# A change to a kernel

A Trainium2 kernel in Tile. Each change is traced through the code before it is run; then its result is given, and at the end why.

## The inputs

From the reference program:

~~~python
D_MODEL = 1024
BATCH = 1
SEQ = 1024
DEPTH = 1
DEC_BATCH = 1
DEC_SEQ = 2048
PAST_LEN = 128
GRID_W = 64
NA_HEADS = 8
NA_HEAD_DIM = 64
NA_WIDTH = NA_HEADS * NA_HEAD_DIM
WIN_R = 8
WIN_C = 16
Q_BLOCK_C = 16
K_BLOCK_C = 32
DN_HEADS = 4
DN_HEAD_DIM = 128
DN_WIDTH = DN_HEADS * DN_HEAD_DIM
CONV_K = 5
CHUNK = 64
N_DIR = 2
EPS = 1e-6
PROJ_SIZES = (3 * NA_WIDTH, NA_WIDTH, 3 * DN_WIDTH, DN_WIDTH, N_DIR * DN_HEADS, N_DIR * DN_HEADS, D_MODEL, D_MODEL)
D_IN = 3 * NA_WIDTH + NA_WIDTH + 3 * DN_WIDTH + DN_WIDTH + 2 * N_DIR * DN_HEADS + 2 * D_MODEL
kernel_name = "hybrid_natten_gdn_encoder"
_drawn_inputs = setup_inputs
def setup_inputs(seed: int = 0) -> dict:
    key = jax.random.key(seed)
    ks = jax.random.split(key, 14)
    nrm = jax.random.normal
    x_prompt = nrm(ks[0], (BATCH, SEQ, D_MODEL), jnp.float32)
    x_sample = nrm(ks[1], (DEC_BATCH, DEC_SEQ, D_MODEL), jnp.float32)
    norm_g = 1.0 + 0.02 * nrm(ks[2], (DEPTH, D_MODEL), jnp.float32)
    w_in = nrm(ks[3], (DEPTH, D_MODEL, D_IN), jnp.float32) * D_MODEL ** -0.5
    attn_q_norm_g = 1.0 + 0.02 * nrm(ks[4], (DEPTH, NA_HEAD_DIM), jnp.float32)
    attn_k_norm_g = 1.0 + 0.02 * nrm(ks[5], (DEPTH, NA_HEAD_DIM), jnp.float32)
    attn_rpb = 0.02 * nrm(ks[6], (DEPTH, NA_HEADS, 2 * WIN_R - 1, 2 * WIN_C - 1), jnp.float32)
    dn_conv_w = nrm(ks[7], (DEPTH, CONV_K, 3 * DN_WIDTH), jnp.float32) * CONV_K ** -0.5
    dn_a_log = jnp.log(jax.random.uniform(ks[8], (DEPTH, N_DIR, DN_HEADS), jnp.float32, minval=1.0, maxval=16.0))
    dt = jnp.exp(jax.random.uniform(ks[9], (DEPTH, N_DIR, DN_HEADS), jnp.float32,
                                    minval=math.log(1e-3), maxval=math.log(1e-1)))
    dn_dt_bias = dt + jnp.log(-jnp.expm1(-dt))
    dn_norm_g = 1.0 + 0.02 * nrm(ks[10], (DEPTH, DN_HEAD_DIM), jnp.float32)
    w_branch_a = nrm(ks[11], (DEPTH, NA_WIDTH, D_MODEL), jnp.float32) * NA_WIDTH ** -0.5
    w_branch_b = nrm(ks[12], (DEPTH, DN_WIDTH, D_MODEL), jnp.float32) * DN_WIDTH ** -0.5
    w_out = nrm(ks[13], (DEPTH, D_MODEL, D_MODEL), jnp.float32) * D_MODEL ** -0.5
    return {"x_prompt": x_prompt, "x_sample": x_sample, "norm_g": norm_g, "w_in": w_in,
            "attn_q_norm_g": attn_q_norm_g, "attn_k_norm_g": attn_k_norm_g, "attn_rpb": attn_rpb,
            "dn_conv_w": dn_conv_w, "dn_a_log": dn_a_log, "dn_dt_bias": dn_dt_bias, "dn_norm_g": dn_norm_g,
            "w_branch_a": w_branch_a, "w_branch_b": w_branch_b, "w_out": w_out}
def setup_inputs(seed=0):
    import zlib
    import numpy as np
    out = dict(_drawn_inputs(seed))
    spreads = {}
    factors = {'norm_g': 5.43,
     'attn_q_norm_g': 8.0,
     'attn_k_norm_g': 8.0,
     'attn_rpb': 112.337,
     'dn_norm_g': 23.926}
    for name, (base, spread) in spreads.items():
        noise = np.random.default_rng([zlib.crc32(name.encode()), seed]).standard_normal(out[name].shape)
        drawn = base * np.exp(spread * noise) if base else spread * noise
        out[name] = __import__('jax').numpy.asarray(drawn.astype(out[name].dtype))
    for name, factor in factors.items():
        out[name] = (out[name] * factor).astype(out[name].dtype)
    return out
~~~

## The kernel

This version passes the check below. Parts that the changes do not touch are left out, as marked.

~~~python
from contextlib import ExitStack
import numpy as np
import concourse.bass as bass
import concourse.tile as tile
from concourse import bass_isa, mybir
F32 = mybir.dt.float32
F16 = mybir.dt.float16
BF16 = mybir.dt.bfloat16
I32 = mybir.dt.int32
AF = mybir.ActivationFunctionType
ALU = mybir.AluOpType
AX = mybir.AxisListType
PSUM = bass.MemoryType.PSUM
DRAM = bass.MemoryType.DRAM
MUL, ADD, SUB, MAX, MIN = ALU.mult, ALU.add, ALU.subtract, ALU.max, ALU.min
D = 1024
# ... lines 17 to 19 left out
BLK = 512
NB = 6
QA, KA, VA, ZA, QB, KB, VB, ZB, BA, GA, GB = 0, 512, 1024, 1536, 2048, 2560, 3072, 3584, 4096, 4112, 5136
# ... lines 23 to 34 left out
def emit(nc, tc, x_prompt, x_sample, norm_g, w_in, attn_q_norm_g, attn_k_norm_g, attn_rpb, dn_conv_w, dn_a_log,
         dn_dt_bias, dn_norm_g, w_branch_a, w_branch_b, w_out, cst, y_prompt, y_sample):
    class Pinned:
        def __init__(self, eng, on=False):
            self.eng, self.on, self.last, self.cost = eng, on, None, 0.0
        def pin(self, on):
            self.on, self.last = on, None
        def __getattr__(self, name):
            f = getattr(self.eng, name)
            def call(*a, **k):
                i = f(*a, **k)
                if name == "transpose":
                    self.cost += 1.0
# ... lines 48 to 53 stand in the diff
                                          mybir.DependencyInfo(mybir.DependencyClass.NoSync, mybir.DependencyReason.DATA),
                                          reason="order")
                    self.last = i
                return i
            return call
    V, S, G, T, SY = (Pinned(e) for e in (nc.vector, nc.scalar, nc.gpsimd, nc.tensor, nc.sync))
# ... lines 60 to 72 left out
    ident = cp.tile([128, 128], F32, name="ident")
    SY.dma_start(ident, cst[:, 0:128])
    pg = cp.tile([128, 1], F32, name="pg")
    def pow2(m, p, s, k, V=V):
        V.tensor_scalar_max(m, m, 1e-30)
        V.tensor_scalar(p.bitcast(I32), m.bitcast(I32), 0x7F800000, None, op0=ALU.bitwise_and)
        V.tensor_scalar(s.bitcast(I32), p.bitcast(I32), -1.0, float((254 + k) << 23), op0=MUL, op1=ADD)
# ... lines 80 to 83 left out
    def allmax(sm, m2, m, ps):
        n = m.shape[1]
        for a in range(0, n, ps[2]):
            c = min(ps[2], n - a)
            pm = ps[0].tile([128, ps[2], 128], F32, name="pm", tag=ps[1])
            for i in range(c):
                T.transpose(pm[:, i], m[:, a + i:a + i + 1].to_broadcast([128, 128]), ident)
            V.tensor_reduce(m2[:, a:a + c], pm[:, 0:c], axis=AX.X, op=MAX)
    def amax(m, t):
        V.tensor_reduce(m, t.rearrange("p k c -> p (k c)"), axis=AX.X, op=MAX, apply_absolute_value=True)
    def whl(hi, lo, st, s):
        S.activation(hi, st, AF.Identity, scale=s)
        V.scalar_tensor_tensor(lo, in0=st, scalar=s, in1=hi, op0=MUL, op1=SUB)
    def gemm(ps, whi, wlo, hh, hl, kt=8, c0=0, c1=128, t0=0, t1=512):
# ... lines 98 to 101 left out
    HB = BLK // 2
    hdr = [dr.tile([128, 2, 2, 8, HB], F16, name=f"hdr{b}") for b in range(NB)]
    obd = [dr.tile([512, BLK], F32, name=f"obd{b}") for b in range(NB)]
    zad = [dr.tile([512, BLK], F32, name=f"zad{b}") for b in range(NB)]
    szd = [dr.tile([512, BLK], F32, name=f"szd{b}") for b in range(NB)]
    gtd = [dr.tile([16, 128, HB], F32, name=f"gtd{i}") for i in range(2 * NB)]
    blk_src = [x_sample[0, BLK * b:BLK * b + BLK, :] for b in range(4)] + \
              [x_prompt[0, BLK * b:BLK * b + BLK, :] for b in range(2)]
    stk = []
    def opn(*a, **k):
        q, t = pool(*a, **k)
        stk.append(q)
        return t
    abp = cp.tile([128, 8], F32, name="abp")
    pab, po_, sab, so_ = (abp[:, i:i + 1] for i in range(4))
    wt0 = dr.tile([128, 6 * 1024], F16, name="wt0")
    ud = dr.tile([48, 120, 32], F32, name="ud")
# ... lines 119 to 125 stand in the diff
        slot = opn("slot", bufs=SLOTS)
        wk = opn("wk", bufs=2)
        ps_tr = opn("ps_tr", bufs=2, space=PSUM)
# ... lines 129 to 132 left out
        TR = (ps_tr, "tr", 4)
        sn = 0
        later, mids, ends_ = {}, [], []
        gens = {c: [] for c in "SOIFHW"}
        def at(n, f, *a):
            later.setdefault(sn + n, []).append((f, a))
        def end(f, *a):
            ends_.append((f, a))
        def mid(f, *a):
# ... lines 142 to 151 stand in the diff
                        else:
                            x[0] = sn + (r or 1)
        def fill(u):
            while T.cost < u:
                if not next(filler, 0):
# ... lines 157 to 163 stand in the diff
            advance("S")
# ... lines 165 to 179 stand in the diff
            def __init__(self, kind, i, c, h=0):
                self.kind, self.i, self.c, self.h, self.left, self.w, self.w_, self.half = kind, i, c, h, 12, None, None, 0
        GT = [(GA, GB)[i % 2] + 128 * (i // 2) for i in range(16)]
        gtile = iter([Tile("g", i, c) for i, c in enumerate(GT)])
        OFF = (0, 0, 0, 0, 3, 5, 7, 9)
        streams = [[Tile("r", i, c + 128 * h, h) for h in range(4)] for i, c in ((1, KB), (0, QB), (2, VB))]
# ... lines 186 to 190 left out
        NT = len(tiles)
        for n, t in enumerate(tiles):
            t.n = n
        wsc, wfc = (dcp.tile([128, NT + 5], F32, name=n) for n in ("wsc", "wfc"))
        wm2 = dcp.tile([128, NT + 20, 2], F32, name="wm2")
        WD = 1
# ... lines 197 to 206 stand in the diff
        Q64 = dcp.tile([128, 4, 64], F32, name="Q64")
        G.memset(ones, 1.0)
        G.memset(wm2, 0.0)
        G.memset(Q64, 0.0)
# ... lines 211 to 213 left out
        def small():
            cwr = wk.tile([60, 128], F32, name="cwr", tag="gr", bufs=1)
            SY.dma_start(cwr, dn_conv_w[0].rearrange("t (g p) -> (t g) p", p=128))
            SY.dma_start(mask_, cst[:, 128:384])
# ... lines 218 to 223 stand in the diff
            V.tensor_scalar_mul(cw, cw_ps[:, :60], 2.0)
# ... lines 225 to 265 stand in the diff
                    yield
                t = half_tiles()
                b, j = divmod(n, 2)
                for i in range(2):
# ... lines 270 to 276 stand in the diff
                at(1, SY.dma_start, hdr[b][:, 1, j], t[1])
        def cols(c, n=128):
            return win[:, c:c + n].rearrange("(k p) c -> p k c", p=128)
        def factors(a, b, ts):
            n = b - a
# ... lines 282 to 288 stand in the diff
                if t.kind == "z":
                    f = wfc[:, t.n:t.n + 1]
# ... lines 291 to 296 stand in the diff
        def staged(src, k):
            n = src.shape[0] // 256
            st = wk.tile([128, n, src.shape[1]], F32, name="wst", tag="xt", bufs=2)
            SY.dma_start(st, src[128 * n * k:128 * n * k + 128 * n].rearrange("(k p) c -> p k c", p=128))
            return st
        def maximum(src, n, k):
            st = staged(src, k)
# ... lines 304 to 306 left out
        def split_tile(t, old, k):
            st = staged(win[:, t.c:t.c + 128], k)
# ... lines 309 to 313 left out
            s, ks = wsc[:, t.n:t.n + 1], slice(4 * k, 4 * k + 4)
            S.activation(t.w_[:, 0, ks], st, AF.Identity, scale=s)
            yield
            V.scalar_tensor_tensor(t.w_[:, 1, ks], in0=st, scalar=s, in1=t.w_[:, 0, ks], op0=MUL, op1=SUB)
            t.half += 1
            if t.half == 2:
# ... lines 320 to 338 stand in the diff
            gq2, gk2 = sm.tile([128, 1], F32, name="gq2", bufs=1), sm.tile([128, 1], F32, name="gk2", bufs=1)
            for j in range(2):
                SY.dma_start(gq2[64 * j:64 * j + 64], attn_q_norm_g[0].rearrange("(p o) -> p o", o=1))
                SY.dma_start(gk2[64 * j:64 * j + 64], attn_k_norm_g[0].rearrange("(p o) -> p o", o=1))
            rp = wk.tile([120, 64], F32, name="rp", tag="gr", bufs=1)
            rp, ng = rp[:, 0:31], rp[:, 32:64]
            SY.dma_start(rp, attn_rpb[0].rearrange("h r c -> (h r) c"))
            G.memset(ng, NEG)
# ... lines 347 to 356 left out
            for ct in range(3):
                SY.dma_start(ud[16 * ct:16 * ct + 16].rearrange("i r k -> r i k"), ng[:, None, :].to_broadcast([120, 16, 32]))
            yield 3
            for ct, off in enumerate((0, -8, -16)):
                for ci in range(16):
                    w0 = (max(ci - 8, 0), ci, min(8 + ci, 16))[ct]
                    d0 = w0 + off - ci + 15
# ... lines 364 to 370 stand in the diff
                maxed[k] += 1
            extra = [v[0][:, 256 * i:256 * i + 256] for v in (w_branch_a, w_branch_b) for i in range(4)]
# ... lines 373 to 392 stand in the diff
                    for s in streams[4:]:
                        for _ in range(2):
                            if extra:
# ... lines 396 to 401 stand in the diff
                yield
            m1 = sm.tile([128, 2], F32, name="am1", bufs=1)
            V.tensor_reduce(m1[:, 0:1], wm2[:, NT + 1:NT + 9], axis=AX.XY, op=MAX)
            V.tensor_reduce(m1[:, 1:2], wm2[:, NT + 9:NT + 17], axis=AX.XY, op=MAX)
            m3 = sm.tile([128, 3], F32, name="am4", bufs=1)
            V.tensor_reduce(m3, wm2[:, NT + 17:NT + 20], axis=AX.X, op=MAX)
            yield
            m2 = sm.tile([128, 2], F32, name="am2", bufs=1)
# ... lines 410 to 412 left out
            m2 = sm.tile([128, 3], F32, name="am3", bufs=1)
# ... lines 414 to 416 left out
            for j, c in enumerate((QA, KA, VA)):
# ... lines 418 to 420 left out
                sts = [staged(win[:, c:c + 128], i) for i in range(2)]
                yield 2
                for i, st in enumerate(sts):
                    whl(wt[:, 0, 4 * i:4 * i + 4], wt[:, 1, 4 * i:4 * i + 4], st, s3[:, j:j + 1])
                yield 2
# ... lines 426 to 432 stand in the diff
                t = ps_mm.tile([128, 2, HB], F32, name="pp", tag="mm")
                banks.extend((t[:, 1], t[:, 0]))
            return banks.pop()
        def full(*f):
            zs.append(f)
            if not banks:
                for f in zs:
                    f[0](*f[1:])
                zs.clear()
# ... lines 442 to 456 left out
        def evacuate(t, n, pp):
            b, j = divmod(n, 2)
            f = wfc[:, t.n:t.n + 1]
            if t.kind == "r":
                if j == 0:
                    raws[t.h, b, t.i] = wk.tile([128, BLK + 4], F32, name=f"raw{t.i}")
# ... lines 463 to 476 stand in the diff
            for c in range(2):
                cs = slice(128 * c, 128 * c + 128)
                for k in range(8):
                    T.matmul(pb[:, c, :], hj[0][:, k, cs], wba[0][:, k, :], start=(k == 0), stop=False)
                    T.matmul(pb[:, c, :], hj[0][:, k, cs], wba[1][:, k, :], start=False, stop=False)
                    T.matmul(pb[:, c, :], hj[1][:, k, cs], wba[0][:, k, :], start=False, stop=(k == 7))
            def read():
                c = 4 * (n // 2 % 2) + 2 * (n % 2)
                S.activation(ba[:, c:c + 2, :], pb, AF.Identity, scale=fba)
                if n % 4 == 3:
# ... lines 487 to 517 stand in the diff
                        yield 1
                        T.matmul(pp, t.w[:, 0, k], hj[1][:, k], start=False, stop=False)
# ... lines 520 to 533 stand in the diff
            def tl(name, bufs=3):
                return wk.tile([128, 8, 8], F32, name=name, bufs=bufs)
# ... lines 536 to 538 left out
            S.activation(nbeta, be, AF.Tanh, scale=0.5)
# ... lines 540 to 588 left out
        class Conv:
            def __init__(self, raw, g, acc, tap, dst):
                self.raw, self.g, self.acc, self.tap, self.dst = raw, g, acc, tap, dst
            def rv(self, t):
                return self.raw[:, t:t + BLK].rearrange("p (c t) -> p c t", c=4)
            def w(self, t):
                return cw[:, 12 * t + self.g:12 * t + self.g + 1]
            def start(self):
                S.activation(self.acc, self.rv(0), AF.Identity, scale=self.w(0))
                S.activation(self.tap, self.rv(1), AF.Identity, scale=self.w(1))
                G.tensor_tensor(self.acc, self.acc, self.tap, op=ADD)
            def more(self, t):
                V.scalar_tensor_tensor(self.acc, in0=self.rv(t), scalar=self.w(t), in1=self.acc, op0=MUL, op1=ADD)
# ... lines 602 to 608 stand in the diff
            o.kh = slot.tile([128, 4, 128], F32, name="kh")
            o.V = slot.tile([128, 4, 128], F32, name="Vt")
            o.P = slot.tile([128, 2, 4, 128], F32, name="P")
            o.IT = slot.tile([128, 2, 4, 128], F32, name="IT")
            o.rq = slot.tile([128, 4], F32, name="rq", bufs=8)
            o.tb, o.bi, o.h, o.b, o.seen = tabs[b // 2], b % 2, h, b, [0, 0]
            o.d0 = 1 if b == 3 or b == 5 else 0
            obs[h, b] = o
            tb, bi, DT = o.tb, o.bi, o.IT
            sk, sv, qv = o.P[:, 0], o.P[:, 1], o.KQ[:, :, 1, :]
            rk, rqt, rv = (raws[h, b, i] for i in (1, 0, 2))
            ck = Conv(rk, 4 + h, sk, o.kh, sk)
            cq = Conv(rqt, h, o.V, qv, qv)
# ... lines 622 to 627 stand in the diff
                for d in range(2):
                    SY.dma_start(DT[:, d], tb.gd[4 * bi:4 * bi + 4, 4 * d + h, :][None, :, :].to_broadcast([128, 4, 128]))
                yield 2
                for d in range(2):
                    G.tensor_tensor(DT[:, d], DT[:, d], mask[:, d, None, :].to_broadcast([128, 4, 128]), op=ADD)
# ... lines 633 to 646 left out
            cq.start()
            yield
            ck.more(4)
            cq.more(2)
            yield
            ck.silu()
# ... lines 653 to 677 stand in the diff
            for c in range(4):
                T.transpose(pt[:, c, :], o.kh[:, c, :], ident)
            S.activation(o.KQ[:, :, 0, :], pt, AF.Copy)
            cv.more(4)
            S.activation(flat(rqt), qv, AF.Square)
            yield
            pn = ps_tr.tile([128, 4, 8], F32, name="pn", tag="tr")
# ... lines 685 to 694 stand in the diff
                T.transpose(pt[:, c, :], sv[:, c, :], ident)
            S.activation(o.V, pt, AF.Copy, scale=0.5)
            opstage[0] = 1
            yield
            while not dec:
# ... lines 700 to 722 left out
        opstage = [1]
# ... lines 724 to 726 left out
        def inverse(h, it):
# ... lines 728 to 730 left out
            X = wk.tile([128, 1056], F32, name="X", bufs=1)
# ... lines 732 to 818 left out
            for l in parts:
                for u in l:
                    for b in range(4):
                        if b % 2:
                            S.activation(u.E[sl(b), :, sl(b)], u.Pd[sl(b)], AF.Copy)
                        else:
# ... lines 825 to 847 stand in the diff
                    T.matmul(lv[B:B + 64, 0, c, :], u.E[A:A + 64, c, B:B + 64], Q64[A:A + 64, c, :], start=True, stop=True)
                V.tensor_copy(Z2[B:B + 64], lv[B:B + 64, 0])
            def level4(u, lv, Z2):
# ... lines 851 to 857 stand in the diff
                lv = ps_lv.tile([128, 4, 4, 32], F32, name="lv", tag="lv")
                for f in (level1, level2, level3, level4):
                    if f is level3:
                        lv = ps_lv.tile([128, 2, 4, 64], F32, name="lv2", tag="lv")
                        Z = Z2
                    f(l[0], lv, Z)
# ... lines 864 to 867 left out
        visits, live, chains = {}, set(), [0]
        SS = {}
        def chain(h, prompt, d):
# ... lines 871 to 875 left out
            for n, (b, c) in enumerate(cs):
# ... lines 877 to 881 left out
                P, IT = o.P[:, d], o.IT[:, d]
# ... lines 883 to 885 left out
                M = o.P[:, o.d0, c, :]
                pk = ps_sc.tile([128, 4, 128], F32, name="pk", tag="sc")
# ... lines 888 to 893 left out
                else:
                    S.activation(t, o.V[:, c, :], AF.Copy, scale=-1.0)
                yield
                T.matmul(pk[:, 0], P[:, c, :], t, start=True, stop=True)
                if not last_chunk:
                    vn2 = wk.tile([128, 128], F32, name="vn2", bufs=3)
# ... lines 900 to 910 stand in the diff
                T.matmul(pk[:, 3], IT[:, c, :], vn, start=True, stop=True)
                if first_chunk:
                    SS[key] = wk.tile([128, 128], F32, name=f"S{int(prompt)}{d}", bufs=1)
# ... lines 914 to 921 stand in the diff
                if o.seen == [15, 15]:
                    go("F", finish(o))
                yield
            chains[0] -= 1
        def finish(o):
            M = o.P[:, o.d0]
# ... lines 928 to 954 left out
        def launch():
            l = todo["half"]
            if l and rel.get(l[0] - 2, sn) < sn:
                n = l.pop(0)
                t = half_tiles()
                for i in range(2):
# ... lines 961 to 967 stand in the diff
                go("O", operands(*l.pop(0)))
            l = todo["inv"]
            if l and not invbusy[0] and opdone.get((l[0][0], 2 * l[0][1] + 1), sn) < sn:
                invbusy[0] = True
                go("I", inverse(*l.pop(0)))
            l = todo["sc"]
            if n_bias and len(rel) > 24:
                go("W", bias_table())
                n_bias.clear()
# ... lines 977 to 1005 stand in the diff
        go("W", weights(1))
        while 59 not in rel or any(todo.values()) or any(gens.values()) or later:
            step_slot()
        for e in (T, V, S, G, SY):
            e.pin(False)
# ... lines 1011 to 1014 left out
    TB = 256
# ... lines 1016 to 1018 left out
    XB = 3
# ... lines 1020 to 1023 left out
    nk = opn("nk", bufs=2)
    wk = opn("nwk", bufs=2)
    sm = opn("nsm", bufs=4)
# ... lines 1027 to 1068 left out
    def load_weights(n, src, hi, lo, done, s=None):
        def load():
            st = wk.tile([128, src.shape[0] // 128, src.shape[1]], F32, name="wst", tag="xt", bufs=XB)
# ... lines 1072 to 1082 left out
            pm = ps_Q.tile([128, 128], F32, name="pm", tag="Q")
# ... lines 1084 to 1086 left out
            m2 = sm.tile([128, 1], F32, name="wm2")
# ... lines 1088 to 1099 left out
        def done(j):
            def f(p):
                w.p[j] = p
                if j == 2:
                    pair_scales(w, VP)
            return f
# ... lines 1106 to 1109 left out
        hh, hl = H[b]
        ts = slice(128 * t, 128 * t + 128)
        pp = ps_mm.tile([128, 384], F32, name="ppn", tag="mm")
# ... lines 1113 to 1146 left out
        pt = ps_Q.tile([128, 2, 256], F32, name="pqk", tag="Q")
# ... lines 1148 to 1155 left out
            w.k[sq] = tuple(nk.tile([128, (2048, 1024)[sq]], F16, name=f"{n}{sq}", bufs=(1, 2)[sq]) for n in ("kh", "kl"))
        qh, ql = w.q[b]
        kh, kl = w.k[sq]
# ... lines 1159 to 1172 left out
        w, b, cb, hd = u.w, u.b, u.cb, u.hd
# ... lines 1174 to 1218 left out
        u.rs = sm.tile([128, 1], F32, name="rsn")
# ... lines 1220 to 1235 left out
        for cb in range(4):
            TP.transpose(pO.rearrange("p (r c) -> p r c", c=64)[:, :, 16 * cb:16 * cb + 16], u.Os[:, cb], ident)
        dst = lambda d: d[u.b][128 * u.w.hp:128 * u.w.hp + 128, :]
        ot = wk.tile([128, BLK], F32, name="otn", bufs=OTB)
        SY.dma_start(ot, dst(zad))
        def gate():
            VP.scalar_tensor_tensor(ot, in0=pO, scalar=u.w.fo, in1=ot, op0=MUL, op1=MUL)
            SY.dma_start(dst(oad), ot)
# ... lines 1244 to 1246 left out
        st = wk.tile([128, kt, src.shape[1]], F32, name="wst", tag="xt", bufs=bufs)
# ... lines 1248 to 1259 left out
    H = [None] * NB
    for b in (4, 5, 0, 1, 2, 3):
        H[b] = [(h1 if b > 3 else hr).tile([128, 8, BLK], F16, name=f"r{n}{b}", tag="h", bufs=4 if b > 3 else 8)
                for n in "hl"]
# ... lines 1264 to 1280 left out
    units, B, C, E, O, sn, done = [], [], [], [], [], 0, 0
    later = {}
    def at(n, eng, f, *a):
        later.setdefault((sn + n, eng), []).append((f, a))
# ... lines 1285 to 1288 left out
        for _ in range(n):
# ... lines 1290 to 1356 left out
        c.i, cs = i, slice(TB * (i % 2), TB * (i % 2) + TB)
# ... lines 1358 to 1362 left out
        c.th = [big(f"th{i}{j}", 2, 4, TB) for j in range(2)]
        for j in range(2):
            SY.dma_start(c.th[j].rearrange("p a k t -> p (a k) t"), gtd[i].rearrange("(e j) p t -> j p e t", j=2)[j])
        G.tensor_tensor(ob, ob, sz, op=MUL)
        m = sm.tile([128, 1], F32, name="om")
        V.tensor_reduce(m, x.rearrange("p a k t -> p (a k t)"), axis=AX.X, op=MAX, apply_absolute_value=True)
        m2 = sm.tile([128, 1], F32, name="om2")
        allmax(sm, m2, m, (ps_g, "g", 1))
        c.pp, s = sm.tile([128, 1], F32, name="opp"), sm.tile([128, 1], F32, name="osp")
# ... lines 1372 to 1396 left out
    wk = opn("pwk", bufs=2)
    sm = opn("psm", bufs=4)
    ps_o = opn("p_o", bufs=4, space=PSUM)
    XB = 4
# ... lines 1401 to 1403 left out
        cs = slice(128 * i, 128 * i + 128)
        split(w_out[0][:, cs], so_, woh[:, :, cs], wol[:, :, cs], XB)
    fab = pw.tile([128, 1], F32, name="fab")
    V.tensor_tensor(fab, pab, po_, op=MUL)
# ... lines 1408 to 1414 left out
        xs, ys, t0 = (x_sample[0], y_sample[0], TB * i) if i < 8 else (x_prompt[0], y_prompt[0], TB * (i - 8))
        fo = sm.tile([128, 1], F32, name="ofo")
        V.tensor_tensor(fo, c.pp, fab, op=MUL)
# ... lines 1418 to 1447 left out
    for n, shape in _OUTS:
# ... lines 1449 to 1453 left out
~~~

## The check

Each version is built for the chip and then run in the instruction-level simulator with its race detector on. The run must end, and the outputs must be finite and agree with the reference within bounds. A version can fail by a data race, a semaphore race, a deadlock, NaN or inf, wrong values, a read of memory that it has not written, or a refusal by the build. The simulator fills memory that was never written with NaN and refuses most reads of bytes that still belong to an earlier tile. Tile gives a tile its slot at its first write; tiles of one tag take their slots in the order in which the code first writes them, while other ready work may be reordered; a deadlock over slots is found when the kernel is built. The race detector takes semaphore waits and drains, with what follows from them, as order. Queue order serves between TensorE's matmuls and transposes, except in the row-tile case below; on another engine it does not order a compute instruction's write after an earlier compute instruction's read, whatever the distance. It also counts as data races, when nothing orders them, two engines on one PSUM bank and 32-partition quadrant, reads included; two matmuls from different row tiles of one tiling mode into one bank and quadrant; and two Pool instructions in which different Q7 cores both read or both write the same 16 partitions, the cores being counted from each operand's start partition. A wait on an engine's compute instruction covers its earlier compute instructions. Most reads of SBUF or PSUM bytes last written under another tensor's name are refused, padding included.

## Change 1, to the kernel above

~~~diff
--- before.py
+++ after.py
@@ -48,6 +48,8 @@
                 elif name == "matmul":
                     n = int(np.prod(a[2].shape[1:]))
                     self.cost += n / 256 if a[2].dtype == F16 else max(0.8, n / 48)
+                else:
+                    self.cost += 100 + max(int(np.prod(x.shape[1:])) for x in list(a) + list(k.values()) if hasattr(x, "shape"))
                 if self.on:
                     if self.last is not None:
                         tc.add_manual_dep(i.ins, self.last.ins.name,
@@ -119,7 +121,7 @@
     gg, pq, npq = (cp.tile([128, 1], F32, name=n) for n in ("gg", "pq", "npq"))
     zf = cp.tile([128, 8], F32, name="zf")
     def deltanet():
-        SLOTS, UNITS, FIRST, LAST = 7, 34.0, (0, 4), (3, 5)
+        SLOTS, UNITS, MOST, FIRST, LAST = 7, 34.0, 3000, (0, 4), (3, 5)
         sm = opn("sm", bufs=4)
         dcp = opn("dcp")
         wdp = opn("wdp", bufs=8)
@@ -142,10 +144,10 @@
             mids.append((f, a))
         def go(c, g):
             gens[c].append([sn, g])
-        def advance(cs):
+        def advance(cs, most=None):
             for c in cs:
                 for x in list(gens[c]):
-                    if x[0] <= sn:
+                    if x[0] <= sn and (most is None or max(V.cost, S.cost) < most):
                         r = next(x[1], "end")
                         if r == "end":
                             gens[c].remove(x)
@@ -157,7 +159,7 @@
                     return
         def step_slot():
             nonlocal sn
-            T.cost = 0.0
+            T.cost = V.cost = S.cost = 0.0
             for f, a in later.pop(sn, ()):
                 f(*a)
             launch()
@@ -165,15 +167,16 @@
             fill(0.25 * UNITS)
             advance("I")
             fill(0.5 * UNITS)
-            advance("O")
+            advance("WH")
+            advance("O", MOST)
             fill(0.75 * UNITS)
             for f, a in mids:
                 f(*a)
             mids.clear()
-            advance("FHW")
             for f, a in ends_:
                 f(*a)
             ends_.clear()
+            advance("F")
             fill(UNITS)
             sn += 1
         class Tile:
@@ -197,10 +200,6 @@
         c1 = dcp.tile([128, 8], F32, name="c1")
         gs, fba, dng, gm, dngz = c1[:, 0:1], c1[:, 1:2], c1[:, 2:3], c1[:, 3:4], c1[:, 4:8]
         grow = slot.tile([128, D], F32, name="grow", tag="KQ")
-        SY.dma_start(grow, norm_g.to_broadcast([128, D]))
-        V.tensor_reduce(gm, grow, axis=AX.X, op=MAX, apply_absolute_value=True)
-        pow2(gm, pg, gs, 0)
-        V.tensor_scalar(grow, grow, gs, 512.0, op0=MUL, op1=MUL)
         mask = dcp.tile([128, 2, 128], BF16, name="mask")
         mask_ = slot.tile([128, 256], F32, name="mask_", tag="IT")
         ones = dcp.tile([128, 8], F32, name="ones")
@@ -218,6 +217,7 @@
             SY.dma_start(dng, dn_norm_g[0].rearrange("(p o) -> p o", o=1))
             SY.dma_start(nal, dn_a_log.rearrange("o d h -> o (d h)").to_broadcast([128, 8]))
             SY.dma_start(dtb, dn_dt_bias.rearrange("o d h -> o (d h)").to_broadcast([128, 8]))
+            yield
             V.tensor_copy(mask.rearrange("p a b -> p (a b)"), mask_)
             cw_ps = ps_tr.tile([128, 512], F32, name="cw_ps", tag="tr")
             T.transpose(cw_ps[:, :60], cwr, ident[:60, :60])
@@ -225,41 +225,56 @@
             S.activation(nal, nal, AF.Exp)
             V.tensor_scalar_mul(nal, nal, -1.0)
         halves, rel = {}, {}
-        def normalised(src):
+        def load_x(g):
             xt = slot.tile([128, D], F32, name="xt", tag="IT")
-            SY.dma_start(xt, src)
-            yield 2
+            SY.dma_start(xt, blk_src[g // 4][128 * (g % 4):128 * (g % 4) + 128, :])
+            return xt
+        def rms(xt):
             jk = slot.tile([128, D], BF16, name="jk", tag="Vt")
             ss = sm.tile([128, 2], F32, name="ss")
             ss, rs = ss[:, 0:1], ss[:, 1:2]
             S.activation(jk, xt, AF.Square, accum_out=ss)
             G.tensor_scalar(ss, ss, 1.0 / D, EPS, op0=MUL, op1=ADD)
             G.tensor_tensor(rs, ss, mhalf, op=ALU.pow)
-            yield
+            G.tensor_scalar(rs, rs, gs, 512.0, op0=MUL, op1=MUL)
+            return rs
+        def normalise(xt, rs):
             V.scalar_tensor_tensor(xt, in0=xt, scalar=rs, in1=grow, op0=MUL, op1=MUL)
-            yield
-            return xt
-        def transposed(xt, hh, hl, t0):
+        def transposed(xt, hh, t0):
+            pts = []
             for half in range(2):
                 pt = ps_sc.tile([128, 4, 128], F32, name="pt", tag="sc")
                 for j in range(4):
                     k = 4 * half + j
                     T.transpose(pt[:, j, :], xt[:, 128 * k:128 * k + 128], ident)
+                pts.append(pt)
+                S.activation(hh[:, 4 * half:4 * half + 4, t0:t0 + 128], pt, AF.Copy)
+            return pts
+        def low_part(pts, hh, hl, t0):
+            for half, pt in enumerate(pts):
                 ks = slice(4 * half, 4 * half + 4)
-                S.activation(hh[:, ks, t0:t0 + 128], pt, AF.Copy)
                 V.tensor_tensor(hl[:, ks, t0:t0 + 128], pt, hh[:, ks, t0:t0 + 128], op=SUB)
         def half_tiles():
             return tuple(hp.tile([128, 8, HB], F16, name=n) for n in ("hh", "hl"))
         ahead = []
         def rows():
             def group(g):
-                xt = yield from normalised(blk_src[g // 4][128 * (g % 4):128 * (g % 4) + 128, :])
+                if x2:
+                    xt, rs = x2.pop(0)
+                else:
+                    xt = load_x(g)
+                    yield 2
+                    rs = rms(xt)
+                    yield
+                normalise(xt, rs)
+                yield
                 ahead.append((g, xt))
             for g in range(2, 24):
-                while len(gens["H"]) + len(ahead) > min(4, 6 - len(live)):
+                while len(gens["H"]) + len(ahead) + len(live) > 4:
                     yield
                 go("H", group(g))
-                yield
+                if g > 3:
+                    yield
         def rows_h():
             for n in range(1, 12):
                 while n > 1 and rel.get(n - 2, sn) >= sn:
@@ -270,7 +285,8 @@
                     while not ahead:
                         yield
                     g, xt = ahead.pop(0)
-                    transposed(xt, *t, 128 * i)
+                    pts = transposed(xt, t[0], 128 * i)
+                    at(1, low_part, pts, *t, 128 * i)
                     yield
                 halves[n] = t
                 at(1, SY.dma_start, hdr[b][:, 0, j], t[0])
@@ -282,7 +298,16 @@
             m3 = sm.tile([128, 3, 8], F32, name="wma", bufs=1)
             m, m2, p = (m3[:, i] for i in range(3))
             V.tensor_reduce(m[:, 0:n], wm2[:, a:b], axis=AX.X, op=MAX)
-            allmax(sm, m2[:, 0:n], m[:, 0:n], TR)
+            pms = []
+            for c in range(0, n, 4):
+                pm = ps_tr.tile([128, 4, 128], F32, name="pm", tag="tr")
+                for i in range(c, min(c + 4, n)):
+                    T.transpose(pm[:, i - c], m[:, i:i + 1].to_broadcast([128, 128]), ident)
+                pms.append(pm)
+            yield
+            for c, pm in zip(range(0, n, 4), pms):
+                k = min(4, n - c)
+                V.tensor_reduce(m2[:, c:c + k], pm[:, 0:k], axis=AX.X, op=MAX)
             pow2(m2[:, 0:n], p[:, 0:n], wsc[:, a:b], 14)
             V.tensor_scalar(wfc[:, a:b], p[:, 0:n], pg, 2.0 ** -24, op0=MUL, op1=MUL)
             for t in ts:
@@ -291,6 +316,9 @@
                     V.tensor_copy(zf[:, 4 * t.i + t.h:4 * t.i + t.h + 1], f)
                     if t.i == 0:
                         V.tensor_tensor(dngz[:, t.h:t.h + 1], dng, f, op=MUL)
+        def both(g):
+            for _ in g:
+                pass
         def two(t, st):
             t.w = wdp.tile([128, 2, 8, 128], F16, name="w")
             whl(t.w[:, 0], t.w[:, 1], st, wsc[:, t.n:t.n + 1])
@@ -320,19 +348,25 @@
                 t.w = t.w_
             yield
         wba = [dcp.tile([128, 8, 16], F16, name=f"wba{i}") for i in range(2)]
-        def first_weights(part, tag):
-            sts = []
-            for t in part:
-                st = slot.tile([128, 8, 128], F32, name="wst", tag=tag)
-                SY.dma_start(st, cols(t.c))
-                amax(wm2[:, t.n, 0:1], st)
-                sts.append(st)
-            return sts
+        def load_first(t, tag):
+            t.st = slot.tile([128, 8, 128], F32, name="wst", tag=tag)
+            SY.dma_start(t.st, cols(t.c))
+        def first_weights(ts):
+            for t in ts:
+                load_first(t, "KQ")
+                yield
+            for t in ts:
+                amax(wm2[:, t.n, 0:1], t.st)
+                yield
+            both(factors(ts[0].n, ts[-1].n + 1, ts))
+            yield
+            for t in ts:
+                two(t, t.st)
+                yield
+        sb = wk.tile([128, 8, 16], F32, name="sb", tag="raw1")
         def beta_weights():
-            sb = wk.tile([128, 8, 16], F32, name="sb", tag="raw1")
-            SY.dma_start(sb, cols(BA, 16))
             amax(wm2[:, NT, 0:1], sb)
-            factors(NT, NT + 1, ())
+            both(factors(NT, NT + 1, ()))
             V.tensor_scalar_mul(fba, wfc[:, NT:NT + 1], 2.0)
             whl(wba[0], wba[1], sb, wsc[:, NT:NT + 1])
         def bias_table():
@@ -364,7 +398,7 @@
                     SY.dma_start(ud[16 * ct + ci, :, w0:w0 + 16], rp[:, d0:d0 + 16])
                     if ci % 2:
                         yield
-        maxed = [0, 0]
+        maxed, facs = [0, 0], [0]
         def weights(k):
             def max_(*a):
                 yield from maximum(*a, k)
@@ -373,20 +407,18 @@
             extra += [w_out[0][:, 128 * i:128 * i + 128] for i in range(8)]
             extra += [win[:, c:c + 128] for c in (QA, KA, VA)]
             extra = list(enumerate(extra, NT + 1))
-            pt = lambda p: [s[p] for s in streams if len(s) > p]
-            n = 0
             for p in range(1, 5):
-                for t in pt(p):
+                ts = [s[p] for s in streams if len(s) > p]
+                for t in ts:
                     yield from max_(win[:, t.c:t.c + 128], t.n)
-                n += len(pt(p))
                 if k:
-                    while maxed[0] < n:
+                    while maxed[0] < maxed[1]:
                         yield
-                    ts = pt(p)
-                    a, b = ts[0].n, ts[-1].n + 1
-                    factors(a, b, ts)
+                    both(factors(ts[0].n, ts[-1].n + 1, ts))
+                    facs[0] = p
                     yield
-            for p in range(1, 5):
+                while facs[0] < p:
+                    yield
                 for s in streams[:4]:
                     yield from split_tile(s[p], s[p - 1], k)
                 if p < 4:
@@ -396,6 +428,9 @@
                                 i, src = extra.pop(0)
                                 yield from max_(src, i)
                         yield from split_tile(s[p], s[p - 1], k)
+                else:
+                    for i, src in extra:
+                        yield from max_(src, i)
             if not k:
                 return
             while maxed[0] < maxed[1]:
@@ -426,7 +461,7 @@
                 for a in range(2):
                     SY.dma_start(wt0[:, 1024 * (3 * a + j):1024 * (3 * a + j + 1)], wt[:, a].rearrange("p k c -> p (k c)"))
         raws, nraw, convdone = {}, {}, set()
-        banks, zs = [], []
+        banks, zs, zq = [], [], []
         ba = dcp.tile([128, 8, 16], F32, name="ba")
         def halfbank():
             if not banks:
@@ -463,14 +498,20 @@
                 S.activation(raws[t.h, b, t.i][:, 2 + HB * j:2 + HB * j + HB], pp, AF.Identity, scale=f)
                 at(1, edges, t.h, b, t.i, j)
                 return
+            while len(zq) > 1:
+                zq[0]()
             th = wk.tile([128, HB], F32, name="thz", bufs=3)
             S.activation(th, pp, AF.Tanh, scale=f)
             if t.kind == "g":
-                at(1, SY.dma_start, gtd[n][t.i], th)
+                SY.dma_start(gtd[n][t.i], th)
                 return
             def z():
+                if z not in zq:
+                    return
+                zq.remove(z)
                 V.scalar_tensor_tensor(th, in0=th, scalar=1.0, in1=pp, op0=ADD, op1=MUL)
-                at(1, SY.dma_start, (szd, zad)[t.i][b][128 * t.h:128 * t.h + 128, HB * j:HB * j + HB], th)
+                SY.dma_start((szd, zad)[t.i][b][128 * t.h:128 * t.h + 128, HB * j:HB * j + HB], th)
+            zq.append(z)
             at(1, z)
         def raw_tables(n, hj):
             pb = halfbank()[:, 0:32].rearrange("p (a b) -> p a b", a=2)
@@ -487,31 +528,38 @@
                     go("F", tables(n // 4))
             full(read)
         def products():
-            for n_ in range(60):
-                p, n = divmod(n_, 12)
-                b, j = divmod(n, 2)
-                while n_ not in halves:
+            work, nxt, tabled = [], 0, 0
+            while work or nxt < 60:
+                while len(work) < 2 and nxt in halves:
+                    act = []
+                    for s, off in zip(streams, OFF):
+                        i, r = divmod(nxt - off, 12)
+                        if nxt >= off and i < len(s):
+                            act.append((s[i], 12 - r))
+                    if nxt < 12:
+                        act.insert(0 if nxt % 2 else len(act), None)
+                    work.append((nxt, halves.pop(nxt), act))
+                    nxt += 1
+                def ok(n, x):
+                    if x is None:
+                        return n == tabled and len(tabs) >= n // 4
+                    t, left = x
+                    if t.w is None or t.left != left:
+                        return False
+                    q = 6 * t.h + n // 2 - 2
+                    return t.kind != "r" or n % 2 or q < 0 or (q, t.i) in convdone
+                x = next(((n_, hj, act, x) for n_, hj, act in work for x in act if ok(n_ % 12, x)), None)
+                if x is None:
                     yield 0
-                hj = halves.pop(n_)
-                act = []
-                for s, off in zip(streams, OFF):
-                    i = (n_ - off) // 12
-                    if n_ >= off and i < len(s):
-                        act.append(s[i])
-                if p == 0 and j:
-                    raw_tables(n, hj)
+                    continue
+                n_, hj, act, x = x
+                act.remove(x)
+                if x is None:
+                    raw_tables(n_, hj)
+                    tabled += 1
                     yield 1
-                while act:
-                    def ok(t):
-                        if t.w is None:
-                            return False
-                        q = 6 * t.h + b - 2
-                        return t.kind != "r" or j or q < 0 or q in convdone
-                    t = next((t for t in act if ok(t)), None)
-                    if t is None:
-                        yield 0
-                        continue
-                    act.remove(t)
+                else:
+                    t = x[0]
                     pp = halfbank()
                     for k in range(8):
                         T.matmul(pp, t.w[:, 0, k], hj[0][:, k], start=(k == 0), stop=False)
@@ -520,14 +568,11 @@
                         yield 1
                         T.matmul(pp, t.w[:, 1, k], hj[0][:, k], start=False, stop=(k == 7))
                         yield 1
-                    full(evacuate, t, n, pp)
                     t.left -= 1
-                if p == 0 and not j:
-                    while len(tabs) < n // 4:
-                        yield 0
-                    raw_tables(n, hj)
-                    yield 1
-                rel[n_] = sn
+                    full(evacuate, t, n_ % 12, pp)
+                if not act:
+                    work = [w for w in work if w[0] != n_]
+                    rel[n_] = sn
         tabs = []
         def tables(u):
             be, al = ba[:, :, 0:8], ba[:, :, 8:16]
@@ -602,7 +647,8 @@
             def silu(self):
                 th = self.rv(0)
                 S.activation(th, self.acc, AF.Tanh, scale=0.5)
-                end(V.scalar_tensor_tensor, self.dst, th, 1.0, self.acc, ADD, MUL)
+            def gate(self):
+                V.scalar_tensor_tensor(self.dst, self.rv(0), 1.0, self.acc, ADD, MUL)
         def operands(h, b):
             o = K()
             o.KQ = slot.tile([128, 4, 2, 128], F32, name="KQ")
@@ -622,6 +668,7 @@
             cv = Conv(rv, 8 + h, sv, o.KQ[:, :, 0, :], sv)
             flat = lambda r: r[:, 0:BLK].rearrange("p (c t) -> p c t", c=4)
             dec = []
+            done = lambda i: end(convdone.add, (6 * h + b, i))
             def decays():
                 while not hasattr(tb, "gd"):
                     yield
@@ -653,25 +700,25 @@
             cq.more(3)
             cv.start()
             yield
+            ck.gate()
+            cq.more(4)
+            yield
             ptk = ps_tr.tile([128, 4, 128], F32, name="ptk", tag="tr")
             for c in range(4):
                 T.transpose(ptk[:, c, :], sk[:, c, :], ident)
             nk = wk.tile([128, 4], F32, name="rqk", bufs=4)
             for c in range(4):
                 S.activation(flat(rk)[:, c], ptk[:, c, :], AF.Square, accum_out=nk[:, c:c + 1])
-            cq.more(4)
+            cq.silu()
             cv.more(2)
             def rsq(r, x):
                 V.tensor_scalar_add(r, x, 4 * EPS)
                 rpow(r, r, mhalf, 4)
             end(rsq, nk, nk)
-            yield
-            for c in range(4):
-                if c % 2:
-                    S.activation(o.kh[:, c, :], ptk[:, c, :], AF.Identity, scale=nk[:, c:c + 1])
-                else:
-                    V.tensor_scalar_mul(o.kh[:, c, :], ptk[:, c, :], nk[:, c:c + 1])
-            cq.silu()
+            done(1)
+            yield
+            V.tensor_tensor(o.kh, ptk, nk[:, :, None].to_broadcast([128, 4, 128]), op=MUL)
+            cq.gate()
             cv.more(3)
             yield
             pt = ps_tr.tile([128, 4, 128], F32, name="ptk2", tag="tr")
@@ -685,10 +732,13 @@
             for c in range(4):
                 T.matmul(pn[:, c, :], flat(rqt)[:, c, :], ones, start=True, stop=True)
             nq = wk.tile([128, 4], F32, name="rqk", bufs=4)
-            rsq(nq, pn[:, :, 0])
+            cv.silu()
+            end(rsq, nq, pn[:, :, 0])
+            done(0)
+            yield
             G.tensor_scalar(o.rq, nq, 128.0 ** -0.5, 1.0, op0=MUL, op1=MUL)
-            cv.silu()
-            end(convdone.add, 6 * h + b)
+            cv.gate()
+            done(2)
             yield
             pt = ps_tr.tile([128, 4, 128], F32, name="ptv", tag="tr")
             for c in range(4):
@@ -825,23 +875,24 @@
                             V.tensor_copy(u.E[sl(b), :, sl(b)], u.Pd[sl(b)])
             yield
             def level1(u, lv, Z):
-                for (a, b) in u.pairs:
-                    for c in range(4):
+                for c in range(4):
+                    for (a, b) in u.pairs:
                         mm32(lv[sl(b), 0, c, :], u.E[sl(a), c, sl(b)], u.Qd[sl(a), c, :], a, b)
                 for (a, b) in u.pairs:
                     S.activation(Z[sl(b)], lv[sl(b), 0], AF.Copy)
+                ca, cb = 32 * u.qa - u.A, 32 * u.qb - u.A
+                V.tensor_copy(Q64[sl(u.qa), :, ca:ca + 32], u.Qd[sl(u.qa)])
+                V.tensor_copy(Q64[sl(u.qb), :, cb:cb + 32], u.Qd[sl(u.qb)])
             def level2(u, lv, Z):
-                for (a, b) in u.pairs:
-                    for c in range(4):
+                for c in range(4):
+                    for (a, b) in u.pairs:
                         mm32(lv[sl(a), 1, c, :], Z[sl(b), c, :], u.Pd[sl(b), c, :], b, a)
                 for c in range(4):
                     mm32(lv[sl(u.qb), 2, c, :], u.Pd[sl(u.qb), c, :], Z[sl(u.qb), c, :], u.qb, u.qb)
-                ca, cb = 32 * u.qa - u.A, 32 * u.qb - u.A
-                V.tensor_copy(Q64[sl(u.qa), :, ca:ca + 32], u.Qd[sl(u.qa)])
-                S.activation(Q64[sl(u.qb), :, cb:cb + 32], u.Qd[sl(u.qb)], AF.Copy)
+                ca = 32 * u.qa - u.A
                 for (a, b) in u.pairs:
                     S.activation(u.E[sl(a), :, sl(b)], lv[sl(a), 1], AF.Copy)
-                V.tensor_copy(Q64[sl(u.qb), :, ca:ca + 32], lv[sl(u.qb), 2])
+                S.activation(Q64[sl(u.qb), :, ca:ca + 32], lv[sl(u.qb), 2], AF.Copy)
             def level3(u, lv, Z2):
                 A, B = u.A, u.B
                 for c in range(4):
@@ -851,7 +902,7 @@
                 A, B = u.A, u.B
                 for c in range(4):
                     T.matmul(lv[A:A + 64, 1, c, :], Z2[B:B + 64, c, :], u.E[B:B + 64, c, B:B + 64], start=True, stop=True)
-                S.activation(u.E[A:A + 64, :, B:B + 64], lv[A:A + 64, 1], AF.Copy)
+                V.tensor_copy(u.E[A:A + 64, :, B:B + 64], lv[A:A + 64, 1])
             for l in parts:
                 Z = wk.tile([128, 4, 32], F32, name="Z", bufs=1)
                 Z2 = wk.tile([128, 4, 64], F32, name="Z2", bufs=1)
@@ -900,11 +951,8 @@
                     S.activation(vn2, pk[:, 0], AF.Identity, scale=col(tb.nbeg))
                 vn = wk.tile([128, 128], F32, name="vn", bufs=3)
                 S.activation(vn, pk[:, 0], AF.Identity, scale=col(tb.nbeta))
-                if not first_chunk:
-                    if first_visit:
-                        S.activation(M, pk[:, 1], AF.Identity, scale=col(tb.egc))
-                    else:
-                        V.scalar_tensor_tensor(M, in0=pk[:, 1], scalar=col(tb.egc), in1=M, op0=MUL, op1=ADD)
+                if not first_chunk and first_visit:
+                    S.activation(M, pk[:, 1], AF.Identity, scale=col(tb.egc))
                 yield
                 if not last_chunk:
                     T.matmul(pk[:, 2], o.kh[:, c, :], vn2, start=True, stop=True)
@@ -914,8 +962,10 @@
                     V.tensor_copy(SS[key], pk[:, 2])
                 elif not last_chunk:
                     V.scalar_tensor_tensor(S0, in0=S0, scalar=col(tb.egl), in1=pk[:, 2], op0=MUL, op1=ADD)
+                if not first_chunk and not first_visit:
+                    V.scalar_tensor_tensor(M, in0=pk[:, 1], scalar=col(tb.egc), in1=M, op0=MUL, op1=ADD)
                 if first_chunk and first_visit:
-                    S.activation(M, pk[:, 3], AF.Copy)
+                    V.tensor_copy(M, pk[:, 3])
                 else:
                     V.tensor_tensor(M, M, pk[:, 3], op=ADD)
                 o.seen[d] |= 1 << c
@@ -961,7 +1011,7 @@
                     SY.dma_start(t[i], hdr[n % 12 // 2][:, i, n % 2])
                 halves[n] = t
             l = todo["op"]
-            if l and len(live) < SLOTS and opstage[0] and nraw.get(l[0], 0) == (6 if l[0][1] in LAST else 9) and \
+            if l and len(live) < SLOTS and len(gens["H"]) + len(ahead) + len(live) < 6 + (len(rel) > 11) and opstage[0] and nraw.get(l[0], 0) == (6 if l[0][1] in LAST else 9) and \
                     len(tabs) > l[0][1] // 2:
                 opstage[0] = 0
                 live.add(l[0])
@@ -977,29 +1027,55 @@
             if l and chains[0] < 3 and (l[0][0], 2 if l[0][1] else l[0][2]) in invdone:
                 chains[0] += 1
                 go("S", chain(*l.pop(0)))
+        for e in (T, V, S, G, SY):
+            e.pin(True)
         pt0 = [s[0] for s in streams]
         t0 = half_tiles()
-        with tc.high_priority(1000):
-            for i in range(2):
-                g = normalised(blk_src[0][128 * i:128 * i + 128, :])
-                try:
-                    while True:
-                        next(g)
-                except StopIteration as e:
-                    transposed(e.value, *t0, 128 * i)
-        beta_weights()
-        small()
-        for part, tag in ((pt0[:4], "P"), (pt0[4:], "KQ")):
-            sts = first_weights(part, tag)
-            factors(part[0].n, part[-1].n + 1, part)
-            for t, st in zip(part, sts):
-                two(t, st)
+        xs = [load_x(g) for g in range(2)]
+        SY.dma_start(grow, norm_g.to_broadcast([128, D]))
+        load_first(pt0[0], "P")
+        SY.dma_start(sb, cols(BA, 16))
+        for t in pt0[1:4]:
+            load_first(t, "P")
+        x2 = [load_x(g) for g in range(2, 5)]
+        V.tensor_reduce(gm, grow, axis=AX.X, op=MAX, apply_absolute_value=True)
+        pow2(gm, pg, gs, 0)
+        rs = [rms(xt) for xt in xs]
+        normalise(xs[0], rs[0])
+        pts = [transposed(xs[0], t0[0], 0)]
+        amax(wm2[:, 0, 0:1], pt0[0].st)
+        f = factors(0, 1, pt0[:1])
+        next(f)
+        normalise(xs[1], rs[1])
+        both(f)
+        low_part(pts[0], *t0, 0)
+        two(pt0[0], pt0[0].st)
+        pts.append(transposed(xs[1], t0[0], 128))
+        low_part(pts[1], *t0, 128)
+        sg = small()
+        next(sg)
+        amax(wm2[:, 1, 0:1], pt0[1].st)
+        both(factors(1, 2, pt0[1:2]))
+        two(pt0[1], pt0[1].st)
+        x2 = [(xt, rms(xt)) for xt in x2]
         halves[0] = t0
         for i in range(2):
             SY.dma_start(hdr[0][:, i, 0], t0[i])
         filler = products()
-        for e in (T, V, S, G, SY):
-            e.pin(True)
+        def rest():
+            for t in pt0[2:4]:
+                amax(wm2[:, t.n, 0:1], t.st)
+            both(factors(2, 4, pt0[2:4]))
+            yield
+            for t in pt0[2:4]:
+                two(t, t.st)
+            yield
+            beta_weights()
+            next(sg, 0)
+            yield
+            for t in pt0[4:]:
+                yield from first_weights([t])
+        go("W", rest())
         go("W", rows_h())
         go("W", rows())
         go("W", weights(0))
~~~

### Trace

1. Diff in order:
- Cost hook: non-transpose, non-matmul calls now add cost.
- `MOST` and `advance(cs, most)`: O stalls when V or S cost reaches 3000. `step_slot` resets V and S costs and runs "WH" before O.
- `grow` preparation moves, and `small` gains a yield.
- `normalised` becomes `load_x`/`rms`/`normalise`. `transposed` returns its "sc" banks, and `low_part` runs one slot later.
- `rows` gets new limits, and `factors` becomes a generator over "tr".
- `load_first` is new and `sb` (tag "raw1") moves out of `beta_weights`; `first_weights` and `beta_weights` are called late; `weights` gains `facs`.
- `evacuate` has queue `zq`; `products` picks from two halves; `raw_tables` is gated by `tabled`.
- `silu` splits into `silu`/`gate`, and `convdone` is keyed per raw.
- Inverse levels swap engines and loop order; chain moves its M update; launch gets a new limit.
- Preamble is rewritten and pinned; `rest()` holds the remaining initial weights.

2. Slot tag "IT" (7 slots). `xs` takes 2 and `x2` takes 3; `mask_` makes 6. Later `rows` starts a group at a sum of at most 4. Launch requires `H + ahead + live < 6`, then 7 once `len(rel) > 11`. The sum is at most 7. "KQ" holds `grow` plus at most 6 live until every first-pass half is released. Both fit.

3. `ss` in `sm`, bufs=4. The two for `xs` are read by `normalise` before the three of `x2` are written. Group g=5 calls `rms` only after its load and `yield 2`, after the three `x2` groups ran `normalise`. At most 4 are held.

4. Scaling. `grow` loses `gs*512`, and `rs` gains it through `G.tensor_scalar(rs, rs, gs, 512.0, ...)`. The operands are SBUF [128,1], with no PSUM, so GpSimd may run it. `pow2(gm, pg, gs, 0)` precedes the first `rms`. The product is unchanged up to rounding.

5. `factors` with "tr", bufs=2. Can two `pm` tiles beside a held `ptk` lock? T writes pm1; V reduces pm1 without needing pm2; pm1's slot then serves pm2. V reaches the `ptk` multiply afterwards. No cycle.

6. `zq`. Before a new `th` is written, `while len(zq) > 1: zq[0]()` leaves at most one pending z, so at most 2 `thz` tiles (bufs=3) wait for their z. A z called early removes itself, and the `at` call later returns at `if z not in zq`.

7. Conv. `ck.gate()` precedes the squares that overwrite `flat(rk)`; `cq.more(4)` is issued before `cq.silu()`; `cq.gate()` precedes `S.activation(flat(rqt), qv, ...)`. `done(0)` follows the `pn` matmuls, and `done(2)` follows `cv.gate()`. Raw reuse stays ordered. `t.left != left` keeps the halves of one tile in order.

8. `products` against the late weights. After the preamble only `pt0[0]` and `pt0[1]` have `w`. `wba` is written by `whl(wba[0], wba[1], ...)` inside `beta_weights()`, which `rest` reaches on its third advance: slot 0 does factors, slot 1 `two`, slot 2 `beta_weights`. Does anything read `wba` sooner? For `nxt = 0`, `act.insert(... len(act), None)` puts None last, and `ok(n, None)` is `n == tabled and len(tabs) >= n // 4`, which is 0 == 0 and 0 >= 0: true. Nothing tests that `wba` exists. The scan passes over `pt0[2]` and `pt0[3]` while `t.w is None` and takes None.

9. Whether that is met depends on the count. One matmul on `hj[..][:, k]` is F16 with 256 columns: cost 1. A tile has 24, so two tiles make 48. Slot 0: `fill(8.5)` issues 9, and `fill(17)` reaches 17. "WH": `rest` runs `factors(2, 4)` with 2 transposes, cost 19. `rows_h` cannot transpose because `ahead` is empty: W advances before H, and groups append only on a later advance. `fill(25.5)` adds 7 (26), and `fill(34)` adds 8. Slot 0 total: 17 + 7 + 8 = 32.

10. Slot 1: costs reset. No second-pass half exists for `launch` and there is no chain. `fill(8.5)` issues 9 (41 total). `fill(17)` continues: after 7 more the total is 48 and T.cost is 16, still below 17. The next call ends `pt0[1]` and rescans. `pt0[2].w` and `pt0[3].w` are still None, as `two` for them comes in this slot's "WH", later. `halves[1]` is absent. None is chosen, and `raw_tables(0, hj)` issues `T.matmul(pb[:, c, :], hj[0][:, k, cs], wba[0][:, k, :], ...)`.

11. Does another line write `wba` first? Printed writers: only `beta_weights`, one slot later in emission. Tile derives dependencies from the order traced, so it would make the later write wait for this read, not the reverse. The margin is one cost unit. `maximum` has lines 304 to 306 left out; a T instruction there in slot 0 would shift the count, but `maximum`'s printed part stages one DMA and its `allmax` counterpart is in `factors`. The printed lines show 49 against 48.

12. `fba`, read when that bank fills, has the same late writer. Its read waits for the second half of the bank, so it is secondary.

13. Remaining places. In level2 the `Q64` copy moves to level1 on V, and level3 reads it after both; the `lv` reads are tracked. In chain, `M` gets `pk[:, 1]` before `pk[:, 3]` is added, all on V. `low_part` holds two "sc" banks for a slot; the bufs of `ps_sc` are left out, so no total is formed. `sb` holds one "raw1" slot until slot 2, and block 0 uses the other.

14. Forecast. The most certain and earliest fault is the `raw_tables(0)` matmul reading `wba` before anything has written it. It is fixed by emission order on every schedule. NaN in `ba` would follow, but the unwritten read comes first. The doubt is the one-unit margin with a few lines unseen.

Verdict before the run: it reads memory that it has not written, or goes out of bounds (chance of passing: 14 in 100).

### Result

The version read memory that it had not written, or went out of bounds.

~~~text
RuntimeError: Attempt to read data for sbuf tensor wba0_153 (id: 26) accessed memory that's uninitialized
~~~

## Trying a fix

Steps 8 to 11 found this fault: the message's sbuf tensor wba0_153 (id: 26) is wba[0], which raw_tables(0, hj) reads in slot 1, while beta_weights() first writes it in slot 2. The None entry in ok(n, x) must wait for that write; this also covers fba in step 12.

~~~diff
--- before.py
+++ after.py
@@ -365,4 +365,5 @@
                 yield
         sb = wk.tile([128, 8, 16], F32, name="sb", tag="raw1")
+        betas = []
         def beta_weights():
             amax(wm2[:, NT, 0:1], sb)
@@ -370,4 +371,5 @@
             V.tensor_scalar_mul(fba, wfc[:, NT:NT + 1], 2.0)
             whl(wba[0], wba[1], sb, wsc[:, NT:NT + 1])
+            betas.append(1)
         def bias_table():
             gq2, gk2 = sm.tile([128, 1], F32, name="gq2", bufs=1), sm.tile([128, 1], F32, name="gk2", bufs=1)
@@ -543,5 +545,5 @@
                 def ok(n, x):
                     if x is None:
-                        return n == tabled and len(tabs) >= n // 4
+                        return betas and n == tabled and len(tabs) >= n // 4
                     t, left = x
                     if t.w is None or t.left != left:
~~~

The list betas is empty until both wba tiles and fba have their writers in the trace, so no None entry is taken earlier. Slots advance while products yields 0, and rest does not depend on products, so the wait ends. Half 0's None entry is taken later. The main risk is a later fault that the first one hid, such as two held sc banks beside chains, whose pool size is left out. Chance of passing: 66 in 100.

The patched version passed the check.

The run confirms that holding None back until `betas` is filled removes the unwritten read, and that the two-bank hold of `pts` meets no fault in the simulator; the patched version was not run on a chip. The patch cures the fault and adds no order beyond the write it needs. It gives up only taking `raw_tables(0, hj)` as filler before slot 2. By the printed lines, calling `beta_weights()` before `filler = products()` would also do; that version was not run.

## Why change 1 failed

Dependencies follow the order in which the code is traced, so a read traced before the first write of its operand gets no wait on it. The rule comes from step 11, and the message bears it out. Before the change, `beta_weights()` stood in the preamble, ahead of `filler = products()`, so every `raw_tables` call came after it.

A chip would be harmed: nothing fills `wba` before the matmul, so `ba` for half 0 would be built from leftover bytes.

The trace in hindsight. The forecast was right. Step 8 decided it by noting that nothing in `ok` tests for `wba`, and steps 9 and 10 placed the read; their counts hold on the printed lines.

Step 13 is false in "all on V": on a first visit `M` is written by `S.activation(M, pk[:, 1], ...)`, with V adding `pk[:, 3]` after it. Step 2 leaves out of its "KQ" count the `wst` tiles that `first_weights([t])` loads under that tag, one at a time, for `pt0[4:]`.

Step 11 rested partly on left-out lines of `maximum`; the message settles that `wba0` was read unwritten, though not in which slot. The second fault, `fba` in step 12, has the same late writer. The patched version does not have it, because `betas` is filled after `fba` is written.

To carry over. When set-up writes move to a later place in the traced order, check that every reader of them is still traced after them. Where a cost-driven filler can pick such a reader, look for a test that holds it back until the write, or count the filler's work up to the slot of the write.
